# A change to a kernel

A Trainium2 kernel in Tile. Each change is traced through the code before it is run; then its result is given, and at the end why.

## The inputs

From the reference program:

~~~python
D_MODEL = 2048
BATCH = 1
SEQ = 256
DEPTH = 1
MLA_HEADS = 8
MLA_Q_RANK = 512
MLA_KV_RANK = 512
MLA_NOPE_DIM = 128
MLA_ROPE_DIM = 64
MLA_V_DIM = 128
MLA_QK_DIM = MLA_NOPE_DIM + MLA_ROPE_DIM
MLA_V_COLS = MLA_HEADS * MLA_V_DIM
ROPE_THETA = 10000.0
DIFF_HEADS = 4
DIFF_QK_DIM = 128
DIFF_V_DIM = 2 * DIFF_QK_DIM
DIFF_QK_COLS = DIFF_HEADS * 2 * DIFF_QK_DIM
DIFF_V_COLS = DIFF_HEADS * DIFF_V_DIM
D_FF = 5632
IN_SPLIT_SIZES = (MLA_Q_RANK, MLA_KV_RANK, MLA_ROPE_DIM, DIFF_QK_COLS, DIFF_QK_COLS, DIFF_V_COLS, D_MODEL, D_MODEL)
IN_COLS = sum(IN_SPLIT_SIZES)
BLOCK_Q = 128
LN_EPS = 1e-5
RMS_EPS = 1e-6
ALPHA = (2 * DEPTH) ** 0.25
BETA = (8 * DEPTH) ** -0.25
kernel_name = 'hybrid_mla_diffattn_macaron_deepnorm'
~~~

The reference program's inputs, by name, type and shape:

~~~text
x: float32 [1, 256, 2048]
positions: int32 [1, 256]
ln1_g: float32 [1, 2048]
ln1_b: float32 [1, 2048]
ffn1_w_gate: float32 [1, 2048, 5632]
ffn1_w_up: float32 [1, 2048, 5632]
ffn1_w_down: float32 [1, 5632, 2048]
w_in: float32 [1, 2048, 8256]
mla_q_norm_g: float32 [1, 512]
mla_w_uq: float32 [1, 512, 1536]
mla_kv_norm_g: float32 [1, 512]
mla_w_uk: float32 [1, 512, 1024]
mla_w_uv: float32 [1, 512, 1024]
diff_lambda_q1: float32 [1, 128]
diff_lambda_k1: float32 [1, 128]
diff_lambda_q2: float32 [1, 128]
diff_lambda_k2: float32 [1, 128]
diff_subln_g: float32 [1, 256]
w_branch_mla: float32 [1, 1024, 2048]
w_branch_diff: float32 [1, 1024, 2048]
w_out: float32 [1, 2048, 2048]
ln2_g: float32 [1, 2048]
ln2_b: float32 [1, 2048]
ffn2_w_gate: float32 [1, 2048, 5632]
ffn2_w_up: float32 [1, 2048, 5632]
ffn2_w_down: float32 [1, 5632, 2048]
ln3_g: float32 [1, 2048]
ln3_b: float32 [1, 2048]
~~~

## The kernel

This version passes the check below. Parts that the changes do not touch are left out, as marked.

~~~python
import heapq
import math
from collections import deque
from contextlib import ExitStack
import concourse.bass as bass
import concourse.tile as tile
from concourse import mybir
from concourse.masks import make_identity
from concourse._compat import with_exitstack
F32 = mybir.dt.float32
F32R = mybir.dt.float32r
I32 = mybir.dt.int32
AF = mybir.ActivationFunctionType
ALU = mybir.AluOpType
AX = mybir.AxisListType
P = 128
T = 256
D = 2048
DFF = 5632
KD = D // P
KF = DFF // P
RANK = 512
ROPE = 64
HALF = ROPE // 2
MH = 8
DH = 4
DV = 256
G = 2
SLOTS = 41
LAG = 7
RING = 10
PRIOR = 300
WARM = 16
ALPHA = 2.0 ** 0.25
LN_EPS = 1e-5
RMS_EPS = 1e-6
LAMBDA_INIT = 0.8 - 0.6 * math.exp(-0.0)
MLA_SCALE = 192 ** -0.5
DIFF_SCALE = 128 ** -0.5
SLOPES = [2.0 ** (-2.0 * (h + 1)) for h in range(DH)]
NEG = -3.0e38
MAGIC = 12582912.0
INV_2PI = 0.15915494309189535
HALF_PI = math.pi / 2.0
PI_LO = 3.1415925
def _parts_of_2pi():
    parts, rest = [6.25], 2.0 * math.pi - 6.25
    for _ in range(6):
        q = 2.0 ** (math.floor(math.log2(rest)) - 5)
        c = math.floor(rest / q) * q
        parts.append(c)
        rest -= c
    return parts
@with_exitstack
def layer_kernel(ctx: ExitStack, tc: tile.TileContext, a: dict, out: bass.AP):
    nc = tc.nc
    V, S, GP, PE = nc.vector, nc.scalar, nc.gpsimd, nc.tensor
    const = ctx.enter_context(tc.tile_pool(name="const", bufs=1))
    wpool = ctx.enter_context(tc.tile_pool(name="wpool", bufs=1))
    apool = ctx.enter_context(tc.tile_pool(name="apool", bufs=1))
    small = ctx.enter_context(tc.tile_pool(name="small", bufs=1))
    psum = ctx.enter_context(tc.tile_pool(name="psum", bufs=1, space=bass.MemoryType.PSUM))
    uid = [0]
    def nm(s):
        uid[0] += 1
        return f"{s}_{uid[0]}"
    def act_tile(shape, dt=F32, name="act"):
        return apool.tile(shape, dt, tag="act", name=nm(name), bufs=SLOTS)
    def tmp_tile(shape, name="tmp", dt=F32):
        return small.tile(shape, dt, tag="tmp", name=nm(name), bufs=6)
    def sm(n, name="sm", dt=F32):
        return small.tile([P, n], dt, tag="sm", name=nm(name), bufs=24)
    def mm_bank(name="mm"):
        return psum.tile([P, 512], F32, tag="bank", name=nm(name), bufs=8)
    def tr_bank(name="tr"):
        return mm_bank(name)
    ident = const.tile([P, P], F32, name="ident")
    make_identity(nc, ident)
    warm = tr_bank()
    mask = const.tile([P, 384], F32, name="mask")
# ... lines 81 to 86 left out
    def later(n, fn):
        uid[0] += 1
        heapq.heappush(todo, (step[0] + n, uid[0], fn))
    def tick():
        step[0] += 1
        while todo and todo[0][0] <= step[0]:
            heapq.heappop(todo)[2]()
    def flush():
        while todo:
            heapq.heappop(todo)[2]()
    class Acts:
        def __init__(self, name, kept=()):
            self.name = name
            self.kept = kept
            self.tiles = {}
            self.ready = set()
            self.raws = {}
            self.forms = {}
        def raw(self, q):
            if q not in self.raws:
                self.raws[q] = act_tile([P, 2, 512], F32, self.name + "raw")
            return self.raws[q]
        def quad(self, q, b):
            if (q, b) not in self.tiles:
                self.tiles[q, b] = act_tile([P, 2, 4, P], F32R, self.name)
            t = self.tiles[q, b]
            return t[:, 0], t[:, 1]
        def put(self, q, b, src, i0=0, n=4):
            hi, lo = self.quad(q, b)
            hi, lo = hi[:, i0:i0 + n, :], lo[:, i0:i0 + n, :]
            if len(src.shape) == 4:
                hi, lo = (v.rearrange("p k (i c) -> p k i c", i=4) for v in (hi, lo))
            split(hi, lo, src)
            self.ready.update((4 * q + i0 + i, b) for i in range(n))
        def at(self, which, k, b):
            assert (k, b) in self.ready, (self.name, k, b)
            return self.tiles[k // 4, b][:, which, k % 4, :]
        def sevens(self, d, blocks=False):
# ... lines 125 to 127 left out
            def k_first(v):
                return v.rearrange("p (k i c) -> p k i c", k=4, i=4) if blocks else v
            def of_raw(r, b):
                return r[:, b, :].rearrange("p (i k c) -> p k i c", i=4, k=4) if blocks else r[:, b, :]
            def keep(p, hi, lo):
                at[p] = [v.rearrange("p (k t) -> p k t", k=4) for v in (hi, lo)]
            def sums():
                a0, a1, c0, c1 = (of_raw(r, b) for r in (ra, rc) for b in range(2))
                fa = st["a"] = act_tile([P, 2, 512], F32, "fa")
                fb = st["b"] = act_tile([P, 2, 512], F32, "fb")
                f5, f6, f7, f3 = (k_first(f[:, i, :]) for f in (fa, fb) for i in range(2))
                for out, in0, in1 in ((f5, a1, c1), (f7, a1, a0), (f6, a0, f5), (f3, c0, f6)):
                    V.tensor_tensor(out=out, in0=in0, in1=in1, op=ALU.subtract)
            def pair(src, p0, p1):
                hi, lo = (act_tile([P, 2, 512], F32R, "xs") for _ in range(2))
                if src is None and blocks:
                    for b in range(2):
                        split(k_first(hi[:, b, :]), k_first(lo[:, b, :]), of_raw(rc, b))
                else:
                    split(hi, lo, rc if src is None else src)
                for i, p in enumerate((p0, p1)):
                    keep(p, hi[:, i, :], lo[:, i, :])
            def minus():
                t = act_tile([P, 2, 512], F32R, "xs")
                n = tmp_tile([P, 512], "neg")
                S.mul(k_first(n), of_raw(ra, 0), -1.0)
                split(t[:, 0, :], t[:, 1, :], n)
                keep(1, t[:, 0, :], t[:, 1, :])
            return [minus, lambda: pair(None, 2, 4), sums, lambda: pair(st["a"], 5, 6), lambda: pair(st["b"], 7, 3)]
    def split(hi, lo, src):
        S.copy(hi, src)
        V.tensor_tensor(out=lo, in0=src, in1=hi.bitcast(F32), op=ALU.subtract)
    ring = []
    loaded, prepared, behind = deque(), deque(), deque()
    lag = [0]
    ahead = [0, 0]
    def set_ring(n):
        while len(ring) > n:
            ring.pop(0)
        while len(ring) < n:
            ring.insert(0, [act_tile([P, 1024], F32R, "wring") for _ in range(2)])
    def catch_up(n):
        while len(behind) > n:
            behind.popleft()()
# ... lines 172 to 174 left out
            moved = False
            if len(loaded) > n_loaded:
                prep, now, later_on = loaded.popleft()
                prep()
                prepared.append((now, later_on))
                moved = True
            if len(prepared) > n_prepared:
                now, later_on = prepared.popleft()
                now()
                behind.append(later_on or (lambda: None))
                catch_up(lag[0])
                tick()
                moved = True
    def look(n_loaded, n_prepared):
        ahead[:] = [n_loaded, n_prepared]
        advance(n_loaded, n_prepared)
    doing, making = [], []
    def unit(load, prep, now, later_on=None):
        if load is not None:
            load()
        todo_prep = [*making, prep]
        todo_now = [*doing, now]
        making.clear()
        doing.clear()
        loaded.append((lambda: [f() for f in todo_prep], lambda: [f() for f in todo_now], later_on))
        advance(*ahead)
    def next_pair():
        assert len(ring) > len(prepared) + lag[0], (len(ring), len(prepared), lag[0])
        catch_up(len(ring) - 1)
        pair = ring.pop(0)
        ring.append(pair)
        return pair
    def products(o, xs, pair, first, last):
        wh, wl = pair
        whole = [(x, wh[:, g, :]) for g, (xh, xl) in enumerate(xs) for x in (xh, xl)]
        whole += [(xh, wl[:, g, :]) for g, (xh, _) in enumerate(xs)]
        for i, (x, w) in enumerate(whole):
            PE.matmul(o, x, w, start=first and i == 0, stop=last and i == len(whole) - 1, skip_group_check=True)
    def project(w, x, k_tiles, width, done, k0=0, hook=None):
        banks = [None, None]
        units = k_tiles // G
        def half(b, j, pair):
            if j == 0:
                banks[b] = mm_bank()
            ks = [k0 + j * G + g for g in range(G)]
            products(banks[b][:, :width], [(x.at(0, k, b), x.at(1, k, b)) for k in ks], pair, j == 0, j == units - 1)
            if j == units - 1:
                done(b, banks[b])
        def one(j):
            st = {}
            def load():
                st["raw"] = wpool.tile([P, G * width], F32, tag="raw", name=nm("raw"), bufs=4)
                nc.sync.dma_start(st["raw"], w[j])
            def prep():
                pair = [t[:, :G * width] for t in next_pair()]
                split(*pair, st["raw"])
                st["pair"] = [t.rearrange("p (g n) -> p g n", g=G) for t in pair]
            return load, prep, lambda: half(0, j, st["pair"]), lambda: half(1, j, st["pair"])
        for j in range(units):
            if hook is not None:
                hook(j)
            unit(*one(j))
    PLACES = {"chain": {1: "X", 6: "X", 7: "X", 5: "Z", 2: "Y", 4: "W", 3: "Z", (0, 0): "Y", (0, 1): "W",
                        (1, 0): "Z", (1, 1): "X"},
              "open": {1: "X", 6: "X", 7: "X", 5: "Q", 2: "Y", 4: "W", 3: "Z", (0, 0): "Y", (0, 1): "W",
                       (1, 0): "Z", (1, 1): "V", (2, 0): "X", (2, 1): "Q"},
              "stream": {1: "U1", 6: "U6", 7: "U7", 5: "Q", 2: "Y", 4: "W", 3: "Z", (0, 0): "Y", (0, 1): "W",
                         (1, 0): "Z", (1, 1): "V"}}
    class Plan:
        def __init__(self):
            self.items, self.before, self.attached, self.made = [], {}, {}, {}
        def at(self, i, fn, inline=False):
            assert i >= 0, i
            (self.before if inline else self.attached).setdefault(i, []).append(fn)
        def ahead_of(self, i, fn):
            self.made.setdefault(i, []).append(fn)
        def run(self):
            for i, item in enumerate(self.items):
                for f in self.before.get(i, ()):
                    f()
                making.extend(self.made.get(i, ()))
                doing.extend(self.attached.get(i, ()))
                item()
    def one_lag():
        lag[0] = 0
        catch_up(0)
        set_ring(6)
        look(3, 4)
    class Pair:
        def __init__(self, x, ws, kind, widths=(512, 512)):
            self.x, self.w, self.kind, self.widths = x, ws, kind, widths
            self.places = PLACES[kind]
            self.banks = {}
            self.blocks = {}
            self.seen = set()
            self.k0 = 0
        def bank(self, what):
            n = self.places[what]
            first = n not in self.banks
            if first:
                self.banks[n] = mm_bank()
            return self.banks[n], first
        def seven(self, d, p, then=None):
            fresh = {1: ("A", 0, 0), 2: ("E", 0, 2), 3: ("D", 1, 2)}
            src = {1: "A", 5: "A", 6: "A", 4: "A", 2: "E", 3: "D", 7: "D"}[p]
            joins = {6: "D", 4: "E"}
            adds = {1: "A", 6: "D"}
            def one(s):
                st = {}
                def load():
                    n, n0, o = fresh[p]
                    t = self.blocks[n, s] = act_tile([P, 1024], F32, "sraw")
                    nc.sync.dma_start(t, self.w[n0][4 * d + o + s])
                def prep():
                    t = self.blocks[src, s]
                    if p in joins:
                        V.tensor_tensor(out=t, in0=t, in1=self.blocks[joins[p], s], op=ALU.add)
                    pair = next_pair()
                    split(*pair, t)
                    st["pair"] = [v.rearrange("p (g n) -> p g n", g=G) for v in pair]
                    if p in adds:
                        nc.gpsimd.dma_start(self.blocks[adds[p], s], self.w[1][4 * d + s], accum_op=ALU.add)
                def now():
                    o, first = self.bank(p)
                    xh, xl = self.x.forms[d][p]
                    products(o, [(xh[:, 2 * s + g], xl[:, 2 * s + g]) for g in range(G)], st["pair"], first, s == 1)
                    if s == 1 and then is not None:
                        then()
                unit(load if p in fresh else None, prep, now)
            return [lambda s=s: one(s) for s in range(2)]
        def plain(self, n, j, then=None, apart=False):
            return [lambda: self.plain_unit(n, j, then, apart)]
        def plain_unit(self, n, j, then, apart):
            st = {}
            width = self.widths[n]
            def load():
                st["raw"] = wpool.tile([P, G * width], F32, tag="raw", name=nm("raw"), bufs=4)
                nc.sync.dma_start(st["raw"], self.w[n][j])
            def prep():
                pair = [v[:, :G * width] for v in next_pair()]
                split(*pair, st["raw"])
                st["pair"] = [v.rearrange("p (g n) -> p g n", g=G) for v in pair]
            def half(b):
                o, first = self.bank((n, b))
                ks = [self.k0 + 2 * j + g for g in range(G)]
                products(o[:, :width], [(self.x.at(0, k, b), self.x.at(1, k, b)) for k in ks], st["pair"], first, True)
                if then is not None:
                    then(b)
            if apart:
                unit(load, prep, lambda: half(0), lambda: half(1))
            else:
                unit(load, prep, lambda: (half(0), half(1)))
    def snapshots():
        ts = [act_tile([P, 2, 512], F32, "snap") for _ in range(2)]
        return [t[:, i, :] for t in ts for i in range(2)]
    ORDER = (1, 2, None, 5, None, 3, 6, None, 4, 7, None)
    EVEN = (1, None, 2, None, 3, None, 5, None, (6, 0), None, (6, 1), None, 4, None, 7)
    def weave(order, sevens, plains):
        plains = list(plains)
        sparse = len(plains) < order.count(None)
        r, seen = [], 0
        for i in order:
            if i is None:
                seen += 1
                if not sparse or seen % 2 == 0:
                    r.append(plains.pop(0))
            elif isinstance(i, int):
                r += sevens[i]
            else:
                r.append(sevens[i[0]][i[1]])
        return r + plains
    def group(x, w0, w1, done):
        pr = Pair(x, (w0, w1), "chain")
        bk = pr.banks
        end = KD // G
        st = {}
        def snap(i, n):
            def f():
                if "t" not in st:
                    st["t"] = snapshots()
                S.copy(st["t"][i], bk[n])
            return f
        def last0(b):
            done(0, b, bk["YW"[b]], st["t"][2 * b], ALU.subtract)
        def last1(b):
            if b == 0:
                done(1, 0, bk["Z"], st["t"][1], ALU.add)
            else:
                done(1, 1, bk["X"], st["t"][3], ALU.add)
        thens = {1: snap(0, "X"), 6: snap(1, "X"), 7: snap(2, "X"), 5: snap(3, "Z")}
        sevens = {p: pr.seven(0, p, thens.get(p)) for p in range(1, 8)}
        plains = [f for n, last in enumerate((last0, last1)) for j in range(4, end)
                  for f in pr.plain(n, j, last if j == end - 1 else None)]
        return weave(ORDER, sevens, plains)
    def opening(x, ws, done, widths=(512, 512)):
        pr = Pair(x, ws, "open", widths)
        end = KD // G
        def last(n):
            return lambda b: done(n, b, pr.banks[("YW", "ZV", "XQ")[n][b]])
        return [f for q in range(KD // 4) for n in range(len(ws)) for j in (2 * q, 2 * q + 1)
                for f in pr.plain(n, j, last(n) if j == end - 1 else None, True)]
    def rows_to_quad(src, b, x, q, gain=None, shift=None):
        t = tr_bank()
        for i in range(4):
            PE.transpose(t[:, i * P:(i + 1) * P], src[:, i * P:(i + 1) * P], ident)
        if gain is not None:
            full = x.raw(q)[:, b, :] if q in x.kept else tmp_tile([P, 512], "full")
            for i in range(4):
                k = 4 * q + i
                S.activation(full[:, i * P:(i + 1) * P], t[:, i * P:(i + 1) * P], AF.Identity,
                             bias=shift[:, k:k + 1], scale=gain[:, k:k + 1])
            t = full
        x.put(q, b, t.rearrange("p (i t) -> p i t", i=4))
    def rstd(v, eps, n, between=None):
        ve = sm(n, "ve")
        V.tensor_scalar(out=ve, in0=v, scalar1=eps, scalar2=None, op0=ALU.add)
        sd = sm(n, "sd")
        S.activation(sd, ve, AF.Sqrt, scale=4.0)
        w = sm(n, "w")
        V.tensor_scalar(out=w, in0=v, scalar1=eps, scalar2=-4.0, op0=ALU.add, op1=ALU.mult)
        if between is not None:
            between()
        y = sm(n, "y")
        V.reciprocal(y, sd)
        t = sm(n, "t")
        if n == 1:
            V.scalar_tensor_tensor(out=t, in0=y, scalar=w, in1=y, op0=ALU.mult, op1=ALU.mult)
        else:
            y2 = sm(n, "y2")
            V.tensor_tensor(out=y2, in0=y, in1=y, op=ALU.mult)
            V.tensor_tensor(out=t, in0=y2, in1=w, op=ALU.mult)
        f = sm(n, "f")
        V.scalar_tensor_tensor(out=f, in0=t, scalar=3.0, in1=y, op0=ALU.add, op1=ALU.mult)
        return f
    def halves(residual, prior, gap, got, done=None, raw=False):
        rows = {}
        def row(i, h):
            t = rows[i, h] = act_tile([P, 1024], F32, "gb")
            nc.gpsimd.dma_start(t, prior[i][0:1, h * 1024:(h + 1) * 1024].partition_broadcast(P))
            later(6, lambda: S.mul(t, t, ALPHA))
        def fetch(b, h):
            t = act_tile([P, 1024], F32, "z")
            nc.gpsimd.dma_start(t, residual[b, :, h * 1024:(h + 1) * 1024])
            got(b, h, t)
            if raw:
                later(8, lambda: S.mul(t, t, ALPHA))
            if prior is None:
                return
            for i, op in ((0, ALU.mult), (1, ALU.add)):
                later(7 + i, lambda i=i, op=op: V.tensor_tensor(out=t, in0=t, in1=rows[i, h], op=op))
            if done is not None:
                later(9, lambda: done(b, h, t))
        n = 0
        for h in range(2):
            jobs = [] if prior is None else [lambda i=i, h=h: row(i, h) for i in range(2)]
            for f in jobs + [lambda b=b, h=h: fetch(b, h) for b in range(2)]:
                later(n, f)
                n += gap
    def polish(res, prior):
        def back(b, h, t):
            nc.gpsimd.dma_start(res[b, :, h * 1024:(h + 1) * 1024], t)
        halves(res, prior, 12, lambda b, h, t: None, back)
    class LayerNorm:
        def __init__(self, scale, residual, last, each, x=None, cols=None, prior=None, raw=False):
            self.scale = scale
            self.x = x
            self.cols = None
            if cols is not None:
                self.cols = [small.tile([P, KD], F32, tag="cols", name=nm("cols"), bufs=4) for _ in range(2)]
                for t, src in zip(self.cols, cols):
                    nc.gpsimd.dma_start(t, src)
            self.each = each
            self.z = [[None, None], [None, None]]
            def got(b, h, t):
                self.z[b][h] = t
            halves(residual, prior, 8 if prior is None else 3, got, raw=raw)
            self.rows = last
            self.gb = None
            self.stats = [small.tile([P, 4, 6], F32, tag="bn", name=nm("bn"), bufs=4) for _ in range(2)]
        def take_row(self, i, h):
            if self.gb is None:
                self.gb = [[None, None], [None, None]]
            t = self.gb[i][h] = act_tile([P, 1024], F32, "gb")
            nc.gpsimd.dma_start(t, self.rows[i][0:1, h * 1024:(h + 1) * 1024].partition_broadcast(P))
        def at(self, c, b):
            return self.z[b][c // 2][:, (c % 2) * 512:(c % 2) * 512 + 512]
        def join(self, c, b, src, sign):
            z = self.at(c, b)
            V.scalar_tensor_tensor(out=z, in0=src, scalar=sign * self.scale, in1=z, op0=ALU.mult, op1=ALU.add)
        def evac(self, c, b, bank):
            z = self.at(c, b)
            with tc.high_priority(offset=PRIOR):
                if self.scale == 1.0:
                    V.tensor_tensor(out=z, in0=bank, in1=z, op=ALU.add)
                else:
                    V.scalar_tensor_tensor(out=z, in0=bank, scalar=self.scale, in1=z,
                                           op0=ALU.mult, op1=ALU.add)
                V.bn_stats(self.stats[b][:, c, :], z)
                if c == 2 and b == 0:
                    S.activation(sm(1, "sq"), self.stats[b][:, c, 0:1], AF.Sqrt, scale=0.0)
                if c == 3:
                    self.normalise(b)
            if c == 3 and self.cols is not None:
                self.turn(b)
        def normalise(self, b):
            mv = sm(2, "mv")
            V.bn_aggr(mv, self.stats[b].rearrange("p a s -> p (a s)"))
            zs = [self.at(c, b) for c in range(4)]
            if self.cols is None:
                gs, bs = ([self.gb[i][c // 2][:, (c % 2) * 512:(c % 2) * 512 + 512] for c in range(4)] for i in range(2))
                def center(c):
                    V.scalar_tensor_tensor(out=zs[c], in0=zs[c], scalar=mv[:, 0:1], in1=gs[c],
                                           op0=ALU.subtract, op1=ALU.mult)
                r = rstd(mv[:, 1:2], LN_EPS, 1, lambda: center(0))
                for c in range(4):
                    if c > 0:
                        center(c)
                    V.scalar_tensor_tensor(out=zs[c], in0=zs[c], scalar=r, in1=bs[c],
                                           op0=ALU.mult, op1=ALU.add)
                    self.each(b, c, zs[c])
                return
            r = rstd(mv[:, 1:2], LN_EPS, 1)
            for c in range(4):
                V.tensor_scalar(out=zs[c], in0=zs[c], scalar1=mv[:, 0:1], scalar2=r,
                                op0=ALU.subtract, op1=ALU.mult)
                self.each(b, c, zs[c])
        def turn(self, b):
            def one(c):
                rows_to_quad(self.at(c, b), b, self.x, c, *self.cols)
            if b == 0:
                for c in range(4):
                    catch_up(3 - c)
                    one(c)
                lag[0] = 0
            else:
                for c in range(4):
                    later(4 + c, lambda c=c: one(c))
                lag[0] = LAG
    def ffn(n, x, wgu, wdn, residual, rows, each, first=None, nxt=None, cols=None, prior=None):
        hb = {}
        hT = dram.tile([KF // 4, 2, P, 512], F32, name=f"hT{n}")
        def put_h(b, q):
            t = tmp_tile([P, 512], "blocks")
            V.transpose(t, hb[b, q])
            for i in range(4):
                nc.gpsimd.dma_start(hT[q, b].rearrange("(g r) (i f) -> i r g f", g=4, i=4)[i],
                                    t[32 * i:32 * (i + 1), :].rearrange("r (g f) -> r g f", g=4))
        def half(c, b, up, gate):
            q = c // 2
            sg = tmp_tile([P, 256], "sg")
            S.activation(sg, gate, AF.Silu)
            if c % 2 == 0:
                hb[b, q] = tmp_tile([P, 512], "hb")
            o = (c % 2) * 256
            V.tensor_tensor(out=hb[b, q][:, o:o + 256], in0=up, in1=sg, op=ALU.mult)
            if c % 2 == 1:
                later(2, lambda: put_h(b, q))
        def gu_done(c, b, bank):
            half(c, b, bank[:, 256:512], bank[:, 0:256])
        def sum_done(c, b, bank, snap, op):
            t = tmp_tile([P, 512], "gus")
            V.tensor_tensor(out=t, in0=bank, in1=snap, op=op)
            half(c, b, t[:, 256:512], t[:, 0:256])
        plan = Plan()
        items, at, ahead_of = plan.items, plan.at, plan.ahead_of
        items += opening(x, (wgu[0], wgu[1]), gu_done)
        for p in range(1, KF // 4):
            items += group(x, wgu[2 * p], wgu[2 * p + 1],
                           lambda n_, b, bank, snap, op, p=p: sum_done(2 * p + n_, b, bank, snap, op))
        for i, f in enumerate(x.sevens(0)):
            (ahead_of if first is not None else at)(i + 10, f)
        if first is not None:
# ... lines 547 to 551 left out
        st = {}
        def get(i, q):
            nc.scalar.dma_start(hx[i].raw(q), hT[q].rearrange("b p f -> p b f"))
        def put(i, q, b):
            hx[i].put(q, b, hx[i].raw(q)[:, b, :].rearrange("p (i k c) -> p k i c", i=4, k=4))
        def take(i, q):
            at(len(items) - 16, lambda: get(i, q))
            for b in range(2):
                at(len(items) - 4 + b, lambda b=b: put(i, q, b))
        for i, (c0, c1) in enumerate(((0, 1), (2, 3))):
            pr = Pair(hx[i], (wdn[c0], wdn[c1]), "stream")
            bk = pr.banks
            sums = {}
            def gather(p, i=i, c0=c0, c1=c1, bk=bk, sums=sums):
                ln = st["ln"]
                if p == 1:
                    sums["t"] = snapshots()
                s1, s2, s3, q5 = sums["t"]
                def more(n, out, bank, src, c, b, sign):
                    def f():
                        if bank is not None:
                            V.tensor_tensor(out=out, in0=bk[bank], in1=src, op=ALU.add)
                        ln.join(c, b, out, sign)
                    later(n, f)
                if p == 1:
                    S.copy(s1, bk["U1"])
                    more(1, s1, None, None, c0, 0, -1.0)
                if p == 6:
                    V.tensor_tensor(out=s2, in0=bk["U6"], in1=s1, op=ALU.add)
                if p == 7:
                    more(1, s3, "U7", s2, c0, 1, -1.0)
                    more(3, s2, "Q", s2, c1, 0, 1.0)
                    more(5, s3, "Q", s3, c1, 1, 1.0)
            def ends(n, i=i, c0=c0, c1=c1, bk=bk):
                names = (("Y", "W"), ("Z", "V"))[n]
                return lambda b: st["ln"].evac((c0, c1)[n], b, bk[names[b]])
            def lone(q, ns=(0, 0, 1, 1), apart=False, i=i, pr=pr):
                if (q, 0) not in pr.seen:
                    pr.seen.add((q, 0))
                    take(i, q)
                js = {0: [2 * q, 2 * q + 1], 1: [2 * q, 2 * q + 1]}
                r = []
                for n in ns:
                    j = js[n].pop(0)
                    r += pr.plain(n, j, ends(n) if j == KF // G - 1 else None, apart)
                return r
            def seven(d, qs, last, i=i, pr=pr, gather=gather):
                t = len(items)
                at(t - 18, lambda: get(i, 2 * d))
                at(t - 16, lambda: get(i, 2 * d + 1))
                for k, f in enumerate(hx_forms(i, d)):
                    at(t + (-5, -3, 0, 6, 3)[k], f)
                for m, q in enumerate(qs):
                    at(t - 12 + 12 * m, lambda q=q: get(i, q))
                    for b in range(2):
                        at(t - 1 + b + 11 * m, lambda q=q, b=b: put(i, q, b))
                plains = [f for q in qs for n in range(2) for g in range(2) for f in pr.plain(n, 2 * q + g)]
                sevens = {p: pr.seven(d, p, (lambda p=p: gather(p)) if last else None) for p in range(1, 8)}
                return weave(EVEN, sevens, plains)
            def hx_forms(i, d):
                box = []
                def step(k):
                    if not box:
                        box.extend(hx[i].sevens(d, True))
                    box[k]()
                return [lambda k=k: step(k) for k in range(5)]
# ... lines 618 to 639 left out
    def at_unit(u, fn):
        def hook(j):
            if j == u:
                fn()
        return hook
    def widen():
        look(3, 2)
        set_ring(RING)
        lag[0] = LAG
    bias = [const.tile([P, 384], F32, name=f"bias{h}") for h in range(DH)]
    sincos = const.tile([P, 2, 2, HALF], F32, name="sincos")
    lam = const.tile([P, 1], F32, name="lam")
    subg = const.tile([P, DV], F32, name="subg")
# ... lines 653 to 701 left out
    def lambdas(lv):
        lp = tmp_tile([P, 2, P], "lp")
        V.tensor_tensor(out=lp, in0=lv[:, 0:2, :], in1=lv[:, 2:4, :], op=ALU.mult)
        ls = sm(2, "ls")
        V.tensor_reduce(out=ls, in_=lp, axis=AX.X, op=ALU.add)
        le = sm(2, "le")
        S.activation(le, ls, AF.Exp)
        ld = sm(1, "ld")
        V.tensor_tensor(out=ld, in0=le[:, 0:1], in1=le[:, 1:2], op=ALU.subtract)
        V.tensor_scalar(out=lam, in0=ld, scalar1=LAMBDA_INIT, scalar2=None, op0=ALU.add)
        V.tensor_scalar(out=subg, in0=subg, scalar1=1.0 - LAMBDA_INIT, scalar2=None, op0=ALU.mult)
    def rope(dst1, dst2, src, b, heads):
        v = src.rearrange("p (h j i) -> p h j i", h=heads, j=2)
        n = heads * ROPE
        tc_ = tmp_tile([P, heads, 2, HALF], "ropec")
        ts_ = tmp_tile([P, heads, 2, HALF], "ropes")
        sin = sincos[:, b, 0, :].unsqueeze(1).unsqueeze(1).to_broadcast([P, heads, 2, HALF])
        cos = sincos[:, b, 1, :].unsqueeze(1).unsqueeze(1).to_broadcast([P, heads, 2, HALF])
        V.tensor_tensor(out=tc_, in0=v, in1=cos, op=ALU.mult)
        V.tensor_tensor(out=ts_, in0=v, in1=sin, op=ALU.mult)
        V.tensor_tensor(out=dst1, in0=tc_[:, :, 0, :], in1=ts_[:, :, 1, :], op=ALU.subtract)
        V.tensor_tensor(out=dst2, in0=ts_[:, :, 0, :], in1=tc_[:, :, 1, :], op=ALU.add)
    def to_cols(row, dst, b, n):
        t = tr_bank()
        for i in range(n):
            PE.transpose(t[:, i * P:(i + 1) * P], row[:, i * P:(i + 1) * P], ident)
        S.copy(dst[:, 0:n, b * P:(b + 1) * P], t[:, :n * P].rearrange("p (i t) -> p i t", i=n))
    def softmax(s, scale, bias_t):
        t = tmp_tile([P, 384], "st")
# ... lines 731 to 736 left out
        p = small.tile([P, 384], F32, tag="p", name=nm("p"), bufs=3)
# ... lines 738 to 743 left out
    SEG = ((0, P), (P, 384))
    def p_cols(p):
        t = tr_bank()
        for i in range(3):
            PE.transpose(t[:, i * P:(i + 1) * P], p[:, i * P:(i + 1) * P], ident)
        pt = small.tile([P, 384], F32, tag="p", name=nm("pt"), bufs=3)
        S.copy(pt, t[:, 0:384])
        return pt
    def mixer(x, norm):
# ... lines 753 to 759 left out
        def c_norm(b, i):
            c = c_row[b][:, i * RANK:(i + 1) * RANK]
            junk = tmp_tile([P, RANK], "junk")
            ss = sm(1, "ss")
            S.activation(junk, c, AF.Square, accum_out=ss)
            ms = sm(1, "ms")
            V.tensor_scalar(out=ms, in0=ss, scalar1=1.0 / RANK, scalar2=None, op0=ALU.mult)
            r = rstd(ms, RMS_EPS, 1)
            V.scalar_tensor_tensor(out=c, in0=c, scalar=r, in1=gain[:, i * RANK:(i + 1) * RANK],
                                   op0=ALU.mult, op1=ALU.mult)
            later(4, lambda: rows_to_quad(c, b, cn, i))
        def c_done(n, b, bank):
            lo, hi = ((0, 512), (512, 800), (800, 1024))[n]
            S.copy(c_row[b][:, lo:hi], bank[:, 0:hi - lo])
            if n == 0:
                later(1 + 2 * b, lambda: c_norm(b, 0))
            if n == 2:
                kr_done(b, bank[:, hi - lo:hi - lo + ROPE])
                later(1 + 2 * b, lambda: c_norm(b, 1))
        def kr_done(b, bank):
            kr = tmp_tile([P, T], "kr_row")
            V.memset(kr[:, 64:192], 0.0)
            rope(kr[:, 0:32].unsqueeze(1), kr[:, 32:64].unsqueeze(1), bank, b, 1)
            V.tensor_copy(kr[:, 192:256], kr[:, 0:64])
            later(5, lambda: to_cols(kr, krT, b, 2))
        def parks(n, name):
            return [dram.tile([2, P, 512], F32, name=f"{name}{c}") for c in range(n)]
        def park_cols(t, dst):
            tr = tr_bank()
            for i in range(4):
                PE.transpose(tr[:, i * P:(i + 1) * P], t[:, i * P:(i + 1) * P], ident)
            u = tmp_tile([P, 512], "turned")
            S.copy(u, tr)
            nc.gpsimd.dma_start(dst, u)
        def fetch_cols(park):
            t = act_tile([P, 4, T], F32, "cols4")
            for b in range(2):
                nc.scalar.dma_start(t[:, :, b * P:(b + 1) * P], park[b].rearrange("p (k t) -> p k t", k=4))
            return t
        def fetch_rows(park):
            t = act_tile([P, 2, 512], F32, "rows4")
            nc.scalar.dma_start(t, park.rearrange("b p f -> p b f"))
            return t
        def summed(park, as_cols):
            def done(n, b, bank, snap, op):
                t = tmp_tile([P, 512], "sum")
                V.tensor_tensor(out=t, in0=bank, in1=snap, op=op)
                if as_cols:
                    later(2, lambda: park_cols(t, park[n][b]))
                else:
                    nc.gpsimd.dma_start(park[n][b], t)
            return done
        def short(ws, k0, finish):
            pr = Pair(cn, ws, "open")
            pr.k0 = k0
            def last(n):
                def f(b):
                    finish(n, b, pr.banks[("YW", "ZV")[n][b]])
                return f
            for j in range(2):
                for n in range(2):
                    if ws[n] is not None:
                        items.extend(pr.plain(n, j, last(n) if j == 1 else None))
        def copied(park, as_cols):
            def finish(n, b, bank):
                t = tmp_tile([P, 512], "copy")
                S.copy(t, bank)
                if as_cols:
                    later(2, lambda: park_cols(t, park[n][b]))
                else:
                    nc.gpsimd.dma_start(park[n][b], t)
            return finish
# ... lines 832 to 835 left out
        def qr_finish(n, b, bank):
            t = tmp_tile([P, 512], "qr")
            tv = t.rearrange("p (h j i) -> p h j i", h=MH, j=2)
            rope(tv[:, :, 0, :], tv[:, :, 1, :], bank, b, MH)
            later(3, lambda: park_cols(t, qrp[b]))
        items += opening(x, [a[f"wc{n}"][0] for n in range(3)], c_done, (512, 288, 288))
        for i, f in enumerate(x.sevens(0)):
            at(i + 17, f)
        at(len(items), one_lag)
# ... lines 845 to 847 left out
        short((a["wuk"][0], a["wuk"][1]), 4, copied(kp, True))
        short((a["wuv"][0], a["wuv"][1]), 4, copied(vp, False))
        t_mla = len(items)
        items += group(x, a["wdk"][0], a["wdk"][1], summed(dkp, True))
        items += group(x, a["wdv"][0], a["wdv"][1], summed(dvp, False))
        t_diff = len(items)
        for f in range(4):
            items += group(x, a["wgm"][f], a["wgd"][f], summed(gp[f], False))
        om = Acts("om")
        od = Acts("od")
        sets = {}
        def mla_head(h):
            st = {}
            def scores():
                s = tr_bank()
                for b, (lo, hi) in enumerate(SEG):
                    n = hi - lo
                    qT, kT, _ = sets["mla", h // 4]
                    PE.matmul(s[:, lo:hi], qT[:, h % 4, b * P:(b + 1) * P], kT[:, h % 4, 0:n],
                              start=True, stop=False)
                    PE.matmul(s[:, lo:hi], sets["qr"][:, h // 2, b * P:(b + 1) * P], krT[:, h % 2, 0:n],
                              start=False, stop=True)
                p, r = softmax(s, MLA_SCALE, mask)
                for b, (lo, hi) in enumerate(SEG):
                    V.tensor_scalar(out=p[:, lo:hi], in0=p[:, lo:hi], scalar1=r[:, b:b + 1], scalar2=None,
                                    op0=ALU.mult)
                st["p"] = p
            def turn():
                st["pt"] = p_cols(st["p"])
            def values():
                pt = st["pt"]
                o = tr_bank()
                v = [sets["mla", h // 4][2][:, b, (h % 4) * P:(h % 4 + 1) * P] for b in range(2)]
                PE.matmul(o[:, 0:T], v[0], pt[:, 0:T], start=True, stop=False)
                PE.matmul(o[:, P:T], v[1], pt[:, T:384], start=False, stop=True)
                u = tmp_tile([P, T], "omu")
                S.copy(u, o[:, 0:T])
                nc.gpsimd.dma_start(omp[h // 4][:, :, (h % 4) * P:(h % 4 + 1) * P].rearrange("b p t -> p b t"),
                                    u.rearrange("p (b t) -> p b t", b=2))
            return scores, turn, values
        def diff_head(h):
            st = {}
            def scores():
                pr = []
                for m in range(2):
                    s = tr_bank()
                    i = 2 * h + m
                    for b, (lo, hi) in enumerate(SEG):
                        dqT, dkT, _ = sets["diff", i // 4]
                        PE.matmul(s[:, lo:hi], dqT[:, i % 4, b * P:(b + 1) * P],
                                  dkT[:, i % 4, 0:hi - lo], start=True, stop=True)
                    pr.append(softmax(s, DIFF_SCALE, bias[h]))
                (p1, r1), (p2, r2) = pr
                rl = sm(2, "rl")
                V.tensor_scalar(out=rl, in0=r2, scalar1=lam, scalar2=None, op0=ALU.mult)
                for b, (lo, hi) in enumerate(SEG):
                    V.tensor_scalar(out=p2[:, lo:hi], in0=p2[:, lo:hi], scalar1=rl[:, b:b + 1], scalar2=None,
                                    op0=ALU.mult)
                    V.scalar_tensor_tensor(out=p1[:, lo:hi], in0=p1[:, lo:hi], scalar=r1[:, b:b + 1],
                                           in1=p2[:, lo:hi], op0=ALU.mult, op1=ALU.subtract)
                st["p"] = p1
            def turn():
                st["pt"] = p_cols(st["p"])
            def values():
                pt = st["pt"]
                o = tr_bank()
                dvh = [sets["diff", h // 2][2][:, b, (h % 2) * DV:(h % 2 + 1) * DV] for b in range(2)]
                PE.matmul(o[:, 0:DV], pt[:, 0:P], dvh[0], start=True, stop=True)
                PE.matmul(o[:, DV:2 * DV], pt[:, P:T], dvh[0], start=True, stop=False)
                PE.matmul(o[:, DV:2 * DV], pt[:, T:384], dvh[1], start=False, stop=True)
                ss = sm(2, "oss")
                junk = tmp_tile([P, 512], "junk")
                for b in range(2):
                    S.activation(junk[:, b * DV:(b + 1) * DV], o[:, b * DV:(b + 1) * DV], AF.Square,
                                 accum_out=ss[:, b:b + 1])
                ms = sm(2, "oms")
                V.tensor_scalar(out=ms, in0=ss, scalar1=1.0 / DV, scalar2=None, op0=ALU.mult)
                r = rstd(ms, RMS_EPS, 2)
                orow = tmp_tile([P, 512], "orow")
                for b in range(2):
                    V.scalar_tensor_tensor(out=orow[:, b * DV:(b + 1) * DV], in0=o[:, b * DV:(b + 1) * DV],
                                           scalar=r[:, b:b + 1], in1=subg, op0=ALU.mult, op1=ALU.mult)
                st["o"] = orow
            def turn2():
                t = tr_bank()
                for i in range(4):
                    PE.transpose(t[:, i * P:(i + 1) * P], st["o"][:, i * P:(i + 1) * P], ident)
                u = tmp_tile([P, 512], "odu")
                S.copy(u, t)
                nc.gpsimd.dma_start(odp[h // 2][:, :, (h % 2) * 256:(h % 2 + 1) * 256].rearrange("b p t -> p b t"),
                                    u.rearrange("p (b t) -> p b t", b=2))
            return scores, turn, values, turn2
        def take(kind, c, i):
            got = sets[kind, c] = []
            parks_of = (qp, kp, vp) if kind == "mla" else (dqp, dkp, dvp)
            for n, (f, p) in enumerate(zip((fetch_cols, fetch_cols, fetch_rows), parks_of)):
                at(i + 2 * n, lambda f=f, p=p: got.append(f(p[c])))
        at(t_mla + 7, lambda: sets.update(qr=fetch_cols(qrp)))
        for c in range(2):
            take("mla", c, t_mla + 8 + 22 * c)
            take("diff", c, t_diff + 10 + 20 * c)
        for h in range(MH):
            for i, f in enumerate(mla_head(h)):
                at(t_mla + 18 + 6 * h + (0, 5, 9)[i], f)
        for h in range(DH):
            for i, f in enumerate(diff_head(h)):
                at(t_diff + 24 + 10 * h + (0, 7, 12, 18)[i], f)
        def back(x_, park, q, i):
            st = {}
            at(i, lambda: st.update(t=fetch_rows(park[q])))
            for b in range(2):
                at(i + 8 + b, lambda b=b: x_.put(q, b, st["t"][:, b, :].rearrange("p (k t) -> p k t", k=4)))
        end = len(items)
        back(om, omp, 0, end - 44)
        back(om, omp, 1, end - 37)
        back(od, odp, 0, end - 28)
        back(od, odp, 1, end - 12)
        gates = {}
        def gate(f):
            for i in range(2):
                gate_half(f, i)
        def gate_half(f, i):
            gates[f, i] = fetch_rows(gp[f][i])
        at(end - 16, lambda: gate_half(0, 0), True)
        at(end - 8, lambda: gate_half(0, 1), True)
        plan.run()
        yq = Acts("y")
        def branch(f):
            g0, g1 = gates[f, 0], gates[f, 1]
            def done0(b, bank):
                V.tensor_tensor(out=g0[:, b, :], in0=bank, in1=g0[:, b, :], op=ALU.mult)
            def done1(b, bank):
                V.tensor_tensor(out=g1[:, b, :], in0=bank, in1=g1[:, b, :], op=ALU.mult)
                V.tensor_tensor(out=g0[:, b, :], in0=g0[:, b, :], in1=g1[:, b, :], op=ALU.add)
                later(5, lambda: rows_to_quad(g0[:, b, :], b, yq, f))
            def open_gates():
                for t in (g0, g1):
                    S.activation(t, t, AF.Sigmoid)
            project(a["wbm"][f], om, MH, 512, done0, hook=at_unit(2, lambda: making.append(open_gates)))
            project(a["wbd"][f], od, MH, 512, done1)
        for f in range(4):
            if f < 3:
                gate(f + 1)
            if f == 1:
                ln = norm()
            branch(f)
        return yq, ln
    dram = ctx.enter_context(tc.tile_pool(name="dram", bufs=1, space=bass.MemoryType.DRAM))
    res = [dram.tile([2, P, D], F32, name=f"res{i}") for i in range(2)]
    xq = Acts("x", (0, 1))
    def first(at, ahead_of):
        for i, q, b in ((0, 0, 0), (1, 0, 1), (3, 1, 0), (4, 1, 1), (6, 2, 0), (7, 2, 1), (9, 3, 0), (10, 3, 1)):
            raw = xq.raw(q)[:, b, :]
            at(i, lambda raw=raw, q=q, b=b: nc.sync.dma_start(raw, a["xT"][q, b]), True)
            ahead_of(4 * q + b, lambda raw=raw, q=q, b=b: xq.put(q, b, raw.rearrange("p (k t) -> p k t", k=4)))
    set_ring(RING)
    look(3, 4)
    lag[0] = 1
    def keep(i):
        def each(b, c, z):
            nc.gpsimd.dma_start(res[i][b, :, c * 512:(c + 1) * 512], z)
        return each
    h1 = Acts("h1", (0, 1))
    ffn(1, xq, a["gu1"], a["dn1"], a["x"], None, keep(0), first, h1, (a["ln1_gc"], a["ln1_bc"]))
    h2 = Acts("h2", (0, 1))
    yq, ln = mixer(h1, lambda: LayerNorm(1.0, res[0], None, keep(1), h2, (a["ln2_gc"], a["ln2_bc"]),
                                         (a["ln1_g"], a["ln1_b"])))
    for c in range(4):
        project(a["w_out"][c], yq, KD, 512, lambda b, bank, c=c: ln.evac(c, b, bank),
                hook=at_unit(0, widen) if c == 3 else None)
    ffn(2, h2, a["gu2"], a["dn2"], res[1], (a["ln3_g"], a["ln3_b"]),
        lambda b, c, z: nc.sync.dma_start(out[b * P:(b + 1) * P, c * 512:(c + 1) * 512], z),
        prior=(a["ln2_g"], a["ln2_b"]))
    look(0, 0)
    catch_up(0)
    flush()
def _chunks(w, width):
    k, n = w.shape
    return w.reshape(k // (G * P), G, P, n // width, width).transpose(3, 0, 2, 1, 4).reshape(
        n // width, k // (G * P), P, G * width)
def _layout(i):
    import numpy as np
    i = {k: np.asarray(v) for k, v in i.items()}
    w = {k: v[0] for k, v in i.items()}
    r = {}
    x = i["x"][0]
    r["x"] = x.reshape(2, P, D)
    r["xT"] = x.T.reshape(4, 4, P, 2, P).transpose(0, 3, 2, 1, 4).reshape(4, 2, P, 512)
    for n in "12":
        g, u = w[f"ffn{n}_w_gate"], w[f"ffn{n}_w_up"]
        gu = np.concatenate([g.reshape(D, DFF // 256, 1, 256), u.reshape(D, DFF // 256, 1, 256)], axis=2)
        r["gu" + n] = _chunks(gu.reshape(D, 2 * DFF), 512)
        dn = w[f"ffn{n}_w_down"].reshape(DFF // 512, 4, 4, 32, D).transpose(0, 2, 1, 3, 4).reshape(DFF, D)
        r["dn" + n] = _chunks(dn, 512)
    win = w["w_in"]
    r["wc0"] = _chunks(win[:, 0:512], 512)
    r["wc1"] = _chunks(win[:, 512:800], 288)
    r["wc2"] = _chunks(win[:, 800:1088], 288)
    r["wdq"] = _chunks(win[:, 1088:2112], 512)
    r["wdk"] = _chunks(win[:, 2112:3136], 512)
    r["wdv"] = _chunks(win[:, 3136:4160], 512)
    r["wgm"] = _chunks(win[:, 4160:6208], 512)
    r["wgd"] = _chunks(win[:, 6208:8256], 512)
    uq = w["mla_w_uq"].reshape(RANK, MH, 192)
    uq = np.concatenate([uq[:, :, 0:128].reshape(RANK, 1024), uq[:, :, 128:].reshape(RANK, 512)], axis=1)
    r["wuq"] = _chunks(uq, 512)
    r["wuk"] = _chunks(w["mla_w_uk"], 512)
    r["wuv"] = _chunks(w["mla_w_uv"], 512)
    r["wbm"] = _chunks(w["w_branch_mla"], 512)
    r["wbd"] = _chunks(w["w_branch_diff"], 512)
    r["w_out"] = _chunks(w["w_out"], 512)
    pos = i["positions"]
    r["pos_row"] = pos.reshape(1, T)
    r["pos_col"] = pos.reshape(2, P).T
    r["inv_freq"] = np.power(np.float32(10000.0), -np.arange(HALF, dtype=np.float32) / np.float32(HALF)).reshape(1, HALF)
    r["c_gain"] = np.concatenate([i["mla_q_norm_g"], i["mla_kv_norm_g"]], axis=1)
    r["subln_g"] = i["diff_subln_g"]
    r["lam"] = np.concatenate([i["diff_lambda_q1"], i["diff_lambda_q2"], i["diff_lambda_k1"], i["diff_lambda_k2"]], axis=1)
    for k in ("ln1_g", "ln1_b", "ln2_g", "ln2_b", "ln3_g", "ln3_b"):
        r[k] = i[k]
        if k[2] != "3":
            r[k + "c"] = i[k].reshape(KD, P).T
    return {k: np.ascontiguousarray(v) for k, v in r.items()}
def _build(arrays):
    import numpy as np
    import concourse.bacc as bacc
    nc = bacc.Bacc("TRN2", target_bir_lowering=False, num_devices=1)
    aps = {k: nc.dram_tensor(f"in_{k}_dram", v.shape, mybir.dt.from_np(v.dtype), kind="ExternalInput").ap()
           for k, v in arrays.items()}
    out = nc.dram_tensor("out_0_dram", (T, D), F32, kind="ExternalOutput").ap()
    with tile.TileContext(nc) as tc:
        layer_kernel(tc, aps, out)
    return nc
def kernel(**inputs):
    from concourse.bass_utils import run_bass_kernel_spmd
    arrays = _layout(inputs)
    nc = _build(arrays)
    r = run_bass_kernel_spmd(nc, [{f"in_{k}_dram": v for k, v in arrays.items()}], core_ids=[0])
    return r.results[0]["out_0_dram"].reshape(1, T, D)
~~~

## The check

Each version is built for the chip and then run in the instruction-level simulator with its race detector on. The run must end, and the outputs must be finite and agree with the reference within bounds. A version can fail by a data race, a semaphore race, a deadlock, NaN or inf, wrong values, a read of memory that it has not written, or a refusal by the build. The simulator fills memory that was never written with NaN and refuses most reads of bytes that still belong to an earlier tile. Tile gives a tile its slot at its first write; tiles of one tag take their slots in the order in which the code first writes them, while other ready work may be reordered; a deadlock over slots is found when the kernel is built. The race detector takes semaphore waits and drains, with what follows from them, as order. Queue order serves between TensorE's matmuls and transposes, except in the row-tile case below; on another engine it does not order a compute instruction's write after an earlier compute instruction's read, whatever the distance. It also counts as data races, when nothing orders them, two engines on one PSUM bank and 32-partition quadrant, reads included; two matmuls from different row tiles of one tiling mode into one bank and quadrant; and two Pool instructions in which different Q7 cores both read or both write the same 16 partitions, the cores being counted from each operand's start partition. A wait on an engine's compute instruction covers its earlier compute instructions. Most reads of SBUF or PSUM bytes last written under another tensor's name are refused, padding included.

## Change 1, to the kernel above

~~~diff
--- before.py
+++ after.py
@@ -327,7 +327,7 @@
     def snapshots():
         ts = [act_tile([P, 2, 512], F32, "snap") for _ in range(2)]
         return [t[:, i, :] for t in ts for i in range(2)]
-    ORDER = (1, 2, None, 5, None, 3, 6, None, 4, 7, None)
+    ORDER = (1, None, 2, None, 5, 3, 6, None, 4, None, 7)
     EVEN = (1, None, 2, None, 3, None, 5, None, (6, 0), None, (6, 1), None, 4, None, 7)
     def weave(order, sevens, plains):
         plains = list(plains)
@@ -1000,7 +1000,7 @@
             raw = xq.raw(q)[:, b, :]
             at(i, lambda raw=raw, q=q, b=b: nc.sync.dma_start(raw, a["xT"][q, b]), True)
             ahead_of(4 * q + b, lambda raw=raw, q=q, b=b: xq.put(q, b, raw.rearrange("p (k t) -> p k t", k=4)))
-    set_ring(RING)
+    set_ring(7)
     look(3, 4)
     lag[0] = 1
     def keep(i):
~~~

### Trace

1. Hunk by hunk.
   - Hunk 1 changes `ORDER`, which `group` passes to `weave`. It moves the plain units among the Strassen-like products, and so touches banks X, Y, Z, W (tag "bank") and the two "snap" tiles (tag "act").
   - Hunk 2 makes the first `set_ring(RING)` into `set_ring(7)`, so 14 "wring" tiles at that point in place of 20.

2. Order of units. `group` gives `weave` 8 plains: n=0 with j=4..7, then n=1 with j=4..7. Both orders hold four `None`, and `sparse` is false because 8 is not below 4. The old order was 1, 2, p4, 5, p5, 3, 6, p6, 4, 7, p7, then the n=1 plains. The new one is 1, p4, 2, p5, 5, 3, 6, p6, 4, p7, 7, then the n=1 plains. The sevens keep the sequence 1, 2, 5, 3, 6, 4, 7, so only the plains move against them.

3. Do the weight blocks stay right? Block A is loaded at 1, added to by the accumulating DMA after 1, split for 5, joined with D at 6 and with E at 4. D is loaded at 3, added to after 6 and split for 7. This sequence is the same as before, and plains use their own "raw" tiles. The weight side is unharmed.

4. Are the PSUM starts right? Y now first meets p4 (b=0) and then 2. W first meets p4 (b=1), then p5, p6, 4, p7. `bank` returns `first = n not in self.banks`, so the first matmul in each bank starts its group, whichever unit that is. Z takes 5, is snapped, takes 3, then (1,0). X takes 1, snap, 6, snap, 7, snap, then (1,1). Each bank has one group at a time over 512 fp32 columns, exactly one 2 KiB bank, so a later start cannot clear a neighbour's bits.

5. Are Y and W complete when they are consumed? p7 with n=0 carries `last0`. By then 2 is in Y, 4 is in W, and p4 to p7 are in both. The banks hold their full sums.

6. Are the snapshots complete at that point? `last0` is `done(0, b, bk["YW"[b]], st["t"][2 * b], ALU.subtract)`. For b=0 it reads t[0]; for b=1 it reads t[2]. The writers are `thens = {1: snap(0, "X"), 6: snap(1, "X"), 7: snap(2, "X"), 5: snap(3, "Z")}`. Hence t[2] is written only when seven 7 finishes at s=1. In the new order p7 stands before seven 7.

7. Could a queue of closures put it back in order? In `unit` each `now` is appended to `loaded`, and `advance` takes `loaded` and `prepared` with `popleft`, so `now` calls run in unit order. `plain` here has `apart=False`, so both halves and their `then(b)` run inside p7's `now`. `sum_done` issues `V.tensor_tensor(out=t, in0=bank, in1=snap, op=op)` at once, with no `later`. The read is therefore emitted before `S.copy(st["t"][2], bk["X"])`.

8. What lies in t[2] then? `snapshots` makes two tiles of [P, 2, 512]; t[2] is half 0 of the second, t[3] is half 1. Seven 5 has written t[3], so the tile has its slot, but its first 2 KiB per partition have no writer under this name. They are fresh memory or the bytes of an earlier "act" tile. Tile tracks dependencies from the traced accesses, so it cannot make this read wait for a write traced later. The first trip is group p=1 of the first `ffn`; every later group repeats it.

9. Does the ring of 7 stop the build earlier? `assert len(ring) > len(prepared) + lag[0]` with look(3, 4) and lag 1 sees at most 4 + 1 = 5 at a prep, and 7 > 5. The deferred half and the prepared pairs cover at most 5 of 7 pairs, so no live pair is reused. After `one_lag` the ring is 6 and lag 0, and 6 > 4. `widen` gives 10 > 2 + 7.

10. `turn(1)` in the first layer norm sets lag 7, which a ring of 7 would not survive. Whether the ring is widened before that is in the part of `ffn` that is left out. The passing version needs at most 2 prepared pairs there, while the first setting allows 4, so some unprinted line changes the settings; what it does to the ring is not known. Space only shrinks from this hunk.

11. Weighing. The unwritten snapshot half is certain on every schedule, from printed lines. An assertion from the smaller ring depends on unprinted lines. The forecast is a refused read of memory that this tile never wrote, at `last0(1)` in the first group.

Verdict before the run: it reads memory that it has not written, or goes out of bounds (chance of passing: 2 in 100).

### Result

The version read memory that it had not written, or went out of bounds.

~~~text
RuntimeError: Attempt to read data for sbuf tensor snap_76_501 (id: 82) accessed memory that's potentially conflicting with
  - x_26_143 (line 68, id: 39)
~~~

## Trying a fix

Steps 6 to 8 found this: `snap_76_501` (id 82) is the second snapshot tile, whose `t[2]` half was read unwritten; line 68 and id 39 belong to `x_26_143`, the slot's earlier owner. Seven 7 must precede the plain carrying `last0`; reordering `ORDER` mends every group.

~~~diff
--- before.py
+++ after.py
@@ -328,5 +328,5 @@
         ts = [act_tile([P, 2, 512], F32, "snap") for _ in range(2)]
         return [t[:, i, :] for t in ts for i in range(2)]
-    ORDER = (1, None, 2, None, 5, 3, 6, None, 4, None, 7)
+    ORDER = (1, None, 2, None, 5, 3, 6, None, 4, 7, None)
     EVEN = (1, None, 2, None, 3, None, 5, None, (6, 0), None, (6, 1), None, 4, None, 7)
     def weave(order, sevens, plains):
~~~

The fourth plain now follows seven 7, so `t[2]` and `t[3]` are written before `last0`; both `last1` reads come later still. The other moved plains and the ring of 7 stay. The run reached the simulator, so every assertion on the ring had passed, and the swap leaves those counts alone. What remains is a slot deadlock or a race from the shifted reads, or a later fault that the refused read hid; each looks unlikely. Chance of passing: 91 in 100.

The patched version passed the check.

The run confirms that the refused read is gone and that the ring of 7 runs to the end beside this order; it was not run on a chip. The patch cures the fault. It gives up one move, the fourth plain's place before seven 7; two moved plains remain. "Seven 7 must precede the plain carrying `last0`" is too strong: that read could instead have been moved behind seven 7.

## Why change 1 failed

The rule, from the message and the stated check: for most reads of SBUF or PSUM, the bytes must have been last written under the reading tile's name. The first kernel was protected by `4, 7, None`, with seven 7 ahead of the plain that carries `last0`.

A chip would be harmed too: by the code, stale bytes are subtracted from W, corrupting the gate and up values of b=1 (not run).

The trace in hindsight. Step 6 decided it, by setting the only writer of t[2] against the place of p7; step 7 closed the escape through queued closures, and step 8 explained why the tile already had a slot. The message names neither the group nor which of the two snapshot tiles was read; that it is the second follows from the code. Step 10 left open whether a ring of 7 meets lag 7, resting on left-out lines of `ffn`. The failing version reached the simulator, so no builder assertion stopped it, and the patched version, which keeps `set_ring(7)`, passed the check to the end.

To carry over. When work items that carry completion callbacks are reordered, list each callback's reads and confirm that every one, down to the half of a shared tile, is written by an item still ahead of it. A sibling half's write gives the tile its slot but does not fill the other half.
